# A change to a kernel

A Trainium2 kernel in raw Bass. Each change is traced through the code before it is run; then its result is given, and at the end why.

## The inputs

From the reference program:

~~~python
D_MODEL = 1024
BATCH = 1
SEQ = 2048
DEPTH = 1
SSM_HEADS = 16
SSM_HEAD_DIM = 64
SSM_INNER = SSM_HEADS * SSM_HEAD_DIM
SSM_GROUPS = 4
SSM_HEADS_PER_GROUP = SSM_HEADS // SSM_GROUPS
SSM_STATE = 128
SSM_CONV = 4
SSM_CHUNK = 128
SSM_CONV_DIM = SSM_INNER + 2 * SSM_GROUPS * SSM_STATE
ATTN_HEAD_DIM = 64
ATTN_SLOTS = 8
ATTN_PATTERNS = ((128, 1), (512, 4), (2048, 16))
ATTN_GROUPS = len(ATTN_PATTERNS)
ATTN_Q_WIDTH = ATTN_GROUPS * ATTN_SLOTS * ATTN_HEAD_DIM
ATTN_KV_WIDTH = ATTN_SLOTS * ATTN_HEAD_DIM
ATTN_BLOCK = 128
SC_WIDTH = 512
SC_CONV = 3
N_BRANCH = 3
NORM_EPS = 1e-6
SPLITS = (
    SSM_INNER,
    SSM_CONV_DIM,
    SSM_HEADS,
    ATTN_Q_WIDTH,
    ATTN_KV_WIDTH,
    ATTN_KV_WIDTH,
    ATTN_KV_WIDTH,
    SC_WIDTH,
    SC_WIDTH,
    SC_WIDTH,
    SC_WIDTH,
    N_BRANCH * D_MODEL,
)
IN_WIDTH = sum(SPLITS)
SPLIT_OFFSETS = tuple(int(o) for o in np.cumsum(SPLITS)[:-1])
kernel_name = "hybrid_ssd_dilated_attn_shortconv"
def setup_inputs(seed: int = 0) -> dict:
    key = jax.random.key(seed)
    ks = jax.random.split(key, 16)
    def nrm(k, shape, scale):
        return jax.random.normal(k, shape, jnp.float32) * scale
    x = nrm(ks[0], (BATCH, SEQ, D_MODEL), 1.0)
    norm_pre = 1.0 + nrm(ks[1], (DEPTH, D_MODEL), 0.05)
    norm_post = 1.0 + nrm(ks[2], (DEPTH, D_MODEL), 0.05)
    w_in = nrm(ks[3], (DEPTH, D_MODEL, IN_WIDTH), D_MODEL ** -0.5)
    ssm_conv_w = nrm(ks[4], (DEPTH, SSM_CONV, SSM_CONV_DIM), SSM_CONV ** -0.5)
    ssm_conv_b = nrm(ks[5], (DEPTH, SSM_CONV_DIM), 0.01)
    dt0 = jnp.exp(jax.random.uniform(ks[6], (DEPTH, SSM_HEADS), jnp.float32,
                                     math.log(1e-3), math.log(1e-1)))
    dt_bias = dt0 + jnp.log(-jnp.expm1(-dt0))
    a_log = jnp.log(jax.random.uniform(ks[7], (DEPTH, SSM_HEADS), jnp.float32, 1.0, 16.0))
    d_skip = 1.0 + nrm(ks[8], (DEPTH, SSM_HEADS), 0.05)
    ssm_norm = 1.0 + nrm(ks[9], (DEPTH, SSM_INNER), 0.05)
    sc_conv_w = nrm(ks[10], (DEPTH, SC_CONV, SC_WIDTH), SC_CONV ** -0.5)
    p_ssm = nrm(ks[11], (DEPTH, SSM_INNER, D_MODEL), SSM_INNER ** -0.5)
    p_attn = nrm(ks[12], (DEPTH, ATTN_KV_WIDTH, D_MODEL), ATTN_KV_WIDTH ** -0.5)
    p_sc = nrm(ks[13], (DEPTH, SC_WIDTH, D_MODEL), SC_WIDTH ** -0.5)
    w_out = nrm(ks[14], (DEPTH, D_MODEL, D_MODEL), D_MODEL ** -0.5)
    return {"x": x, "norm_pre": norm_pre, "norm_post": norm_post, "w_in": w_in,
            "ssm_conv_w": ssm_conv_w, "ssm_conv_b": ssm_conv_b, "dt_bias": dt_bias,
            "a_log": a_log, "d_skip": d_skip, "ssm_norm": ssm_norm, "sc_conv_w": sc_conv_w,
            "p_ssm": p_ssm, "p_attn": p_attn, "p_sc": p_sc, "w_out": w_out}
def setup_inputs(seed=0):
    import zlib
    import numpy as np
    out = dict(_drawn_inputs(seed))
    spreads = {}
    factors = {'ssm_conv_b': 6.037, 'd_skip': 9.164}
    for name, (base, spread) in spreads.items():
        noise = np.random.default_rng([zlib.crc32(name.encode()), seed]).standard_normal(out[name].shape)
        drawn = base * np.exp(spread * noise) if base else spread * noise
        out[name] = __import__('jax').numpy.asarray(drawn.astype(out[name].dtype))
    for name, factor in factors.items():
        out[name] = (out[name] * factor).astype(out[name].dtype)
    return out
~~~

## The kernel

This version passes the check below. Parts that the changes do not touch are left out, as marked.

~~~python
import itertools
from contextlib import ExitStack
import concourse.bass as bass
from concourse import mybir
F32 = mybir.dt.float32
F32R = mybir.dt.float32r
ALU = mybir.AluOpType
ACT = mybir.ActivationFunctionType
P = 128
SEQ, DM = 2048, 1024
KC = DM // P
TILES = SEQ // P
BANK = 512
# ... lines 14 to 16 left out
HALF = SEQ // 2
# ... lines 18 to 20 left out
PAIR = 2 * HDIM
# ... lines 22 to 35 left out
class Scope:
# ... lines 37 to 41 left out
    def ps(self, name, shape, dt=F32):
        return self.stack.enter_context(self.nc.psum_tensor(name, shape, dt))
    def sem(self, name):
        return self.stack.enter_context(self.nc.semaphore(name))
# ... lines 46 to 94 left out
def projection_stage(nc, w, d, kept, wt, v, v_all, ident, eps, spare):
    BPREP, TSTEP, DT, CHAIN = 1, 9, (41, 44), 46
    with ExitStack() as stack:
# ... lines 98 to 112 left out
        acc = s.ps("p_acc", [P, 8, BANK])
        raw = [wt["raw"][:, 0], wt["raw"][:, 1], raw_b[:, 0], raw_b[:, 1]]
        w_hi, w_lo = wt["w_hi"], wt["w_lo"]
        work = wt["work"][:].rearrange("p a n -> p (a n)")
# ... lines 117 to 142 left out
        sums_made, first_hi, hi_made, w_made, prod = (
            cleared("p_" + n) for n in ("sums_r", "first_hi", "hi_r", "w_made", "prod"))
        p1_made, mixed_in = cleared("p_p1_r"), cleared("p_sums_r2")
        stored = cleared_sems("p_stored", 4)
# ... lines 147 to 149 left out
        summed, std_made, rstd_made, scaled, turned = (
# ... lines 151 to 182 left out
        with nc.Block() as block:
# ... lines 184 to 319 left out
            def _(pool):
# ... lines 321 to 326 left out
                def lo(u, k):
                    pool.wait_ge(hi_made, PRODUCTS * (u - 1) + k + 1)
                    tt(w_lo[:, k], weight(u, k), w_hi[:, k], ALU.subtract).then_inc(w_made, 1)
# ... lines 330 to 338 left out
                def first_set():
                    a11, a12, a21, a22 = (raw[m][:, 4 * k:4 * k + 4].rearrange("p c n -> p (c n)")
                                          for m in range(2) for k in range(2))
                    def split(k):
# ... lines 343 to 385 left out
            def _(pe):
# ... lines 387 to 411 left out
                for u in range(NSETS):
                    half = SETS[u][2]
                    for k in range(PRODUCTS):
# ... lines 415 to 432 left out
                        for c in range(4):
                            hi, lo = (x[:, k, c * P:(c + 1) * P] for x in (w_hi, w_lo))
# ... lines 435 to 831 left out
def ssd_gates_stage(nc, w, d, h, wt, v, ident, eps, spare, first):
    PAIRS, UNITS, ITEMS = TILES // 2, 3 * DM // P, 6
    raw = wt["raw"]
    w_hi, w_lo = (wt[n][:].rearrange("p k n -> p (k n)")[:, :3 * DM].rearrange("p (s c n) -> p s c n", s=3, c=KC)
                  for n in ("w_hi", "w_lo"))
    dt, cs, ecs, elast, wdec, tri, dskip = (v[n] for n in ("dt", "cs", "ecs", "elast", "wdec", "tri", "dskip"))
    with ExitStack() as stack:
# ... lines 839 to 856 left out
        acc = s.ps("s_acc", [P, BANK])
# ... lines 858 to 863 left out
        xdt_ready, xdec_ready, squared, std_made, rstd_made, yn_made, out_made = (
            s.sem(n) for n in ("s_xdt_r", "s_xdec_r", "s_sq_r", "s_std_r", "s_rstd_r", "s_yn_r",
                               "s_out_r"))
        stored, carried = s.sem("s_stored"), s.sem("s_carried")
        raw_loaded, w_hi_made, g_stored = s.sem("s_raw_loaded"), s.sem("s_whi_r"), s.sems("s_g_stored", 2)
# ... lines 869 to 878 left out
        w_made = s.sem("s_w_made")
# ... lines 880 to 885 left out
        with nc.Block() as block:
            @block.sync
            def _(sp):
# ... lines 889 to 905 left out
                def chunks(i, last):
                    for k in range(2):
# ... lines 908 to 923 left out
                        if last and k:
# ... lines 925 to 927 left out
                            sp.dma_start(spare[:, SEQ:].bitcast(F32), d["qs"][4, 0]).then_inc(first["q1"], 16)
                        store_item(i, 3 * k + 2)
                        sp.wait_ge(out_taken, c + 2)
                        sp.dma_start(d["y_ssm"][:, :, bass.ds(c * P, P)].rearrange("b p t -> p b t"), y_out[:]
                                     ).then_inc(stored, 16)
# ... lines 933 to 938 left out
                sp.wait_ge(stored, 16 * TILES + 16)
                for j in range(2):
                    sp.wait_ge(g_stored[j], 16 * UNITS + 16)
            @block.gpsimd
            def _(pool):
                def split(u, slot):
                    pool.wait_ge(raw_loaded, 16 * u - 16)
                    wait_alone(pool, item_made, 2 * u, carried)
                    pool.tensor_copy(w_hi[:, slot], raw[:, 0]).then_inc(w_hi_made, 1)
                    pool.wait_ge(w_hi_made, u)
                    pool.tensor_tensor(w_lo[:, slot], raw[:, 0], w_hi[:, slot], ALU.subtract).then_inc(w_made, 1)
# ... lines 950 to 977 left out
            def _(pe):
# ... lines 979 to 982 left out
                with pe.Fori(0, PAIRS) as i:
                    for k in range(2):
                        c = 2 * i + k
                        b_t, c_t = xbc_t[:, k, 8:12], xbc_t[:, k, 12:16]
                        def gates(half):
                            j, part = 3 * k + half // 2, half % 2
                            slot = (j // 2 + 2) % 3
                            if part == 0:
                                if j % 2 == 0:
                                    pe.wait_ge(w_made, 3 * i + j // 2 + 1)
                                pe.wait_ge(item_taken, ITEMS * i + j + 1)
                            for b in range(4 * part, 4 * part + 4):
                                hi, lo = (h[:, 2 * (j % 2) + b // 4, q, b % 4] for q in range(2))
# ... lines 996 to 1052 left out
            def _(act):
# ... lines 1054 to 1056 left out
                act.sem_inc(stored, 16)
                act.sem_inc(item_taken, 1)
                act.sem_inc(loaded[0], 16)
                act.activation(w_hi[:, 0], raw[:, 0], ACT.Copy).then_inc(w_hi_made, 1)
# ... lines 1061 to 1076 left out
                def chunks(i, last_pair):
                    for k in range(2):
                        c = 2 * i + k
                        def take_item(j):
                            act.wait_ge(item_made, ITEMS * i + j + 5)
                            act.wait_ge(g_stored[j % 2], 48 * i + 16 * (j // 2) + 16)
                            act.activation(g_out[:, j % 2], acc[:], ACT.Copy).then_inc(item_taken, 1)
# ... lines 1084 to 1099 left out
                        last.then_inc(squared, 1)
                        act.wait_ge(squared, c + 1)
                        act.activation(std[:], ss[:], ACT.Sqrt, bias=eps[:], scale=1.0 / GW).then_inc(std_made, 1)
# ... lines 1103 to 1106 left out
                        act.wait_ge(stored, 16 * c + 16)
# ... lines 1108 to 1114 left out
            def _(dve):
# ... lines 1116 to 1118 left out
                dve.sem_inc(w_made, 1)
                dve.wait_ge(w_hi_made, 1)
                dve.tensor_tensor(w_lo[:, 0], raw[:, 0], w_hi[:, 0].bitcast(F32), ALU.subtract).then_inc(w_made, 1)
                dve.wait_ge(norm_loaded, 16)
                tt, stt = dve.tensor_tensor, dve.scalar_tensor_tensor
                with dve.Fori(0, PAIRS) as i:
                    for k in range(2):
                        c = 2 * i + k
                        dve.wait_ge(cb_ready, c + 1)
                        tt(cbm[:], ps_m[:, BANK:].rearrange("p (g l) -> p g l", l=P),
                           tri[:].unsqueeze(1).to_broadcast([P, GROUPS, P]), ALU.mult).then_inc(cbm_ready, 1)
                        dve.wait_ge(cbm_ready, c + 1)
                        def combine(g):
                            dve.wait_ge(decay_made, 4 * c + g + 3)
                            dve.wait_ge(y_made, 4 * c + g + 7)
                            tt(mix[:, g % 2], fall[:, g % 2], cbm[:, g].unsqueeze(1).to_broadcast([P, 4, P]),
                               ALU.mult).then_inc(mix_made, 1)
                        def take(g):
                            at = slice(g * GW, (g + 1) * GW)
                            dve.wait_ge(y_made, 4 * c + g + 9)
                            tt(heads(y[:, at]), heads(ps_y[:, g % 2, 1]), spread(ecs[:, bass.ds(c * HEADS + 4 * g, 4)], 4),
                               ALU.mult).then_inc(yo_ready, 1)
                            dve.wait_ge(yo_ready, 4 * c + g + 1)
                            tt(y[:, at], ps_y[:, g % 2, 0], y[:, at], ALU.add).then_inc(y_taken, 1)
# ... lines 1143 to 1152 left out
                        tt(y[:], y[:], xd[:], ALU.add).then_inc(skip_added, 1)
                        dve.wait_ge(skip_added, c + 1)
                        dve.wait_ge(z_transposed, c + 1)
                        tt(yg[:], ps_x[:], y[:], ALU.mult).then_inc(gated, 1)
                        dve.wait_ge(sdec_ready, c + 1)
                        dve.wait_ge(update_made, c + 2)
                        tt(state[:], ps_m[:], sdec[:], ALU.add).then_inc(state_made, 1)
                        dve.wait_ge(std_made, c + 1)
                        dve.reciprocal(rstd[:], std[:]).then_inc(rstd_made, 1)
                        dve.wait_ge(rstd_made, c + 1)
                        for g in range(GROUPS):
                            at = slice(g * GW, (g + 1) * GW)
                            last = stt(yn[:, at], yg[:, at], rstd[:, g:g + 1], norm_b[:, at], ALU.mult, ALU.mult)
                        last.then_inc(yn_made, 1)
def load_first_block(sp, w, d, raw, y_lo, loaded):
    for c in range(8):
        sp.dma_start(y_lo[c].bitcast(F32), d["y_ssm"][c, :, :HALF]).then_inc(loaded, 16)
    for p, at, n in (("p_ssm", 0, 8), ("p_sc", 8, 4)):
        sp.dma_start(raw[:, at:at + n], w[p][0, :, :P].rearrange("(c p) n -> p c n", p=P)).then_inc(loaded, 16)
def load_weights_of(sp, w, raw, m, branches, loaded):
    for br in branches:
        _, p, at, n = BRANCHES[br]
        sp.dma_start(raw[:, at:at + n], w[p][0, :, m * P:(m + 1) * P].rearrange("(c p) n -> p c n", p=P)
# ... lines 1176 to 1182 stand in the diff
def attention_stage(nc, w, d, ident, raw, y_lo, work, spare, first, split, att_all, handed, att_stored):
    NB, PAIRS = TILES, SLOTS // 2
    dil = [x[1] for x in PATTERNS]
    blocks = [[(r, n) for r in range(x) for n in range(SEQ // x // P)] for x in dil]
    steps = [(g, sl, b) for sl in range(2) for g in range(3) for b in range(0, NB, 2)]
    NS, NV = len(steps), 12
    SPAN = NB // 2
    ALL = NS * PAIRS
    FIRST = NV // 3
# ... lines 1192 to 1199 left out
    with ExitStack() as stack:
        s = Scope(nc, stack)
        q_s = [spare[:, :SEQ], spare[:, SEQ:], s.sb("a_q", [P, SEQ], F32R)[:]]
# ... lines 1203 to 1231 left out
        stored = att_stored
# ... lines 1233 to 1246 left out
        def evacuate(eng, parity, copy, j):
# ... lines 1248 to 1251 left out
            if width(g, b) == width(g, b + 1) == 2 * P:
                copy(probs_t[:, j % 4], ps_t[:, n % 4]).then_inc(t_taken[parity], 1)
            elif width(g, b + 1) == P:
                copy(probs_t[:, j % 4, 1::2], ps_t[:, n % 4, 1::2]).then_inc(t_taken[parity], 1)
            else:
                copy(probs_t[:, j % 4, 1:], ps_t[:, n % 4, 1:]).then_inc(t_taken[parity], 1)
# ... lines 1258 to 1280 left out
        def split_lo(pool, unit, sl):
            pool.wait_ge(k_hi_made, unit + FIRST)
            pool.tensor_tensor(k_lo[:, sl], k_raw, k_hi[:, sl].bitcast(F32), ALU.subtract).then_inc(k_made, 1)
# ... lines 1284 to 1291 left out
        with nc.Block() as block:
            @block.sync
            def _(sp):
# ... lines 1295 to 1300 left out
                def store(i, g):
                    sp.wait_ge(o_taken, 24 * i + 12 + 4 * g + 6)
                    to = d["att"][g, :, i:i + 1]
                    for r in range(stores[g]):
                        if g == 1:
                            n = NB // dil[1]
                            sp.dma_start(to.rearrange("(n p r) o q -> r p n (o q)", p=P, r=dil[1])[r],
                                         att[g][:, r * n:(r + 1) * n]
                                         ).then_inc(stored[g], 16)
                        else:
                            order = "(n p) o q -> p n (o q)" if g == 0 else "(p n) o q -> p n (o q)"
                            sp.dma_start(to.rearrange(order, p=P), att[g]
                                         ).then_inc(stored[g], 16)
                def load_ahead():
# ... lines 1315 to 1317 left out
                    for c in range(4):
                        sp.dma_start(first_sc(work, c), d["y_sc"][c, :, :HALF]).then_inc(handed["sc_loaded"], 16)
                    sp.wait_ge(handed["w"], 1)
# ... lines 1321 to 1339 left out
                sp.wait_ge(stored[0], 16 * stores[0] * (PAIRS + 1))
            @block.gpsimd
            def _(pool):
# ... lines 1343 to 1363 left out
                pool.wait_ge(handed["w_hi"], 1)
                pool.tensor_tensor(next_w_lo, raw[:, :FIRST_W], next_w_hi.bitcast(F32), ALU.subtract).then_inc(handed["w"], 1)
                for c in range(FIRST_Y):
                    pool.wait_ge(handed["y_hi"], c + 1)
                    pool.tensor_tensor(y_lo[c], y_lo[c].bitcast(F32), first_y_hi(spare, c).bitcast(F32), ALU.subtract
                                       ).then_inc(handed["y0"], 1)
# ... lines 1370 to 1447 left out
            def _(act):
                act.sem_inc(exped, 4)
                act.sem_inc(t_taken[1], 2)
                copy = lambda to, of: act.activation(to, of, ACT.Copy)
# ... lines 1452 to 1455 left out
                for j in range(ALL + 2):
# ... lines 1457 to 1469 left out
                    if j == ALL - 20:
                        act.wait_ge(next_loaded, 160)
                        act.wait_ge(s_made, NS + NS // 2 * (2 * PAIRS - 1))
                        copy(next_w_hi, raw[:, :FIRST_W]).then_inc(handed["w_hi"], 1)
                    if j in y_at:
                        c = y_at[j]
                        act.wait_ge(s_made, scored(2 * PAIRS, c * HALF // SEQ))
                        copy(first_y_hi(spare, c), y_lo[c].bitcast(F32)).then_inc(handed["y_hi"], 1)
# ... lines 1478 to 1482 left out
            def _(dve):
# ... lines 1484 to 1486 left out
                for g in range(3):
                    dve.sem_inc(stored[g], 16 * stores[g])
# ... lines 1489 to 1494 left out
                for j in range(ALL + 5):
                    if j < ALL:
                        g, sl, b = steps[j % NS]
                        if j % SPAN == 0:
                            dve.wait_ge(stored[g], 16 * stores[g] * (j // NS + 1))
                        dve.wait_ge(exped, j + 1)
                        dve.wait_ge(s_made, j + 1 + NS)
                        for e in range(2):
                            n = width(g, b + e)
                            last = dve.tensor_tensor_reduce(
                                out=scores[:, j % 4, e, 2 * P - n:], in0=ps_s[:, j % 2, e, 2 * P - n:],
                                in1=bands[g][:, 2 * P - n:], scale=-HDIM ** -0.5, scalar=-NEG, op0=ALU.add, op1=ALU.min,
                                accum_out=att[g][:, b + e, 2 * OUT_W + sl:2 * OUT_W + sl + 1])
                        last.then_inc(masked, 1)
                    if j in v_at and turn_of["v", *v_at[j]] % 2 == 0:
                        evacuate_v(dve, 0, dve.tensor_copy, v_at[j])
                    if 2 <= j < ALL + 2 and turn_of["p", j - 2] % 2 == 0:
                        evacuate(dve, 0, dve.tensor_copy, j - 2)
                    if j >= 6 and j % 2 == 0:
                        grp = j // 2 - 3
                        g, sl, b = steps[2 * grp % NS]
                        dve.wait_ge(o_made, 2 * grp + 6)
                        dve.tensor_copy(att[g][:, b:b + 4, sl * OUT_W:(sl + 1) * OUT_W], ps_o[:, grp % 2, :, :OUT_W]
# ... lines 1518 to 1525 stand in the diff
        y_hi_of_rest, y_lo_of_rest = s.sb("b_yhi", [P, 12, HALF], F32R), s.sb("b_ylo", [P, 8, HALF], F32R)
        y_hi = [first_y_hi(spare, c) for c in range(FIRST_Y)] + [y_hi_of_rest[:, c] for c in range(12)]
        w_hi, w_lo = (x[:].rearrange("p k (c n) -> p k c n", n=P) for x in split_keys)
        att = att_all[:, :N_ATT].rearrange("p (t g a q) -> p t g a q", t=2, g=3, q=PAIR + 4)
        g_t = att_all[:, N_ATT:N_ATT + N_GT].rearrange("p (q t) -> p q t", t=2 * P)
        flat = work[:].rearrange("p k t -> p (k t)")
        gate = flat[:, :3 * HALF].rearrange("p (b t) -> p b t", b=3)
        total = [flat[:, 3 * HALF:], total_odd[:]]
        top = s.sb("b_top", [P, 2, SLOTS])
# ... lines 1535 to 1546 stand in the diff
        y_loaded = s.sems("b_y_loaded", 8)
        gate_loaded, gate_made, acc_made = (s.sems("b_" + n, 3) for n in ("gate_loaded", "gate_r", "acc_r"))
        partial_loaded, raw_loaded = s.sems("b_partial_loaded", 2), handed["raw_loaded"]
        w_hi_made, w_made, y_hi_made, y0_made = (handed[n] for n in ("w_hi", "w", "y_hi", "y0"))
        y1_made, share_made = s.sem("b_y1_r"), s.sem("b_share_r")
        w_first_hi, w_first_made = s.sem("b_wfirst_hi"), s.sem("b_wfirst_r")
        turned = s.sem("b_turned")
        gated = s.sem("b_gated")
        ya_made = s.sem("b_ya_r")
        y_stored = s.sem("b_y_stored")
        summed = s.sem("b_summed")
# ... lines 1558 to 1577 left out
        with nc.Block() as block:
            @block.sync
            def _(sp):
                def load_weights(first, u, branches=None):
                    m = u - (0 if first == 0 else LATE if first < SECOND else SECOND)
                    for br, (_, p, at, n) in enumerate(BRANCHES):
                        if branches is not None and br not in branches:
                            continue
                        if chunks_of(first).start <= at < chunks_of(first).stop:
                            sp.wait_ge(w_made, LATE if first == LATE else LATE + 2 + br if branches is not None else u)
# ... lines 1588 to 1590 left out
                def load_gate(lane, br, m, half):
                    block_of = (0, 2, 1)[br]
                    sp.dma_start(gate[:, lane], d["gates"][bass.ds(NM * block_of + m, 1), :, half * HALF:(half + 1) * HALF
                                                           ].rearrange("o p t -> p (o t)")).then_inc(gate_loaded[lane], 16)
                def load_y(br):
                    y, _, at, n = BRANCHES[br]
                    for c in range(n):
                        sp.dma_start(y_raw[at + c], d[y][c, :, HALF:]).then_inc(y_loaded[(at + c) // 2], 16)
# ... lines 1599 to 1610 left out
                def load_late(u):
                    k = u % 2
                    sp.wait_ge(summed, max(u, LATE + 1))
                    load_gate(k, 2, u - LATE, 0)
                    sp.wait_ge(stored[k], 16 * (u // 2) + 16)
                    sp.dma_start(total[k], total_of(u - LATE, 0)).then_inc(partial_loaded[k], 16)
                for g, stores in enumerate((1, PATTERNS[1][1], 1)):
                    sp.wait_ge(att_stored[g], 16 * stores * (SLOTS // 2 + 1))
                load_att(0)
                for u in range(SECOND):
# ... lines 1621 to 1628 left out
                    for lane, br in lanes(u, k) if merging else ():
                        if u == 0:
                            sp.wait_ge(y0_made, FIRST_SC + lane + 1)
                        sp.wait_ge(summed, u + 1 if u < LATE else max(9, 2 * u - (7 if lane == 2 else 8)))
# ... lines 1633 to 1646 left out
                    if u == SECOND - 1:
                        sp.wait_ge(acc_made[0], SECOND - 2)
# ... lines 1649 to 1655 left out
                    elif FULL <= u < SECOND - 1:
                        load_att(pair + 1)
                    elif u == SECOND - 1:
                        sp.wait_ge(acc_made[1], SECOND - 2)
                        load_y(1)
                        sp.wait_ge(acc_made[2], SECOND - FULL)
                        sp.wait_ge(y_stored, 16 * 4 + 16)
                        load_y(2)
                    sp.wait_ge(summed, u + 2 if u < FULL else 2 * u - 5)
                    sp.dma_start(total_of(m, 0), total[k]).then_inc(stored[k], 16)
                def second_half(i, last):
                    for k in range(2):
                        u = SECOND + 2 * i + k
                        for lane, br in lanes(SECOND, k):
                            sp.wait_ge(summed, 2 * u - (7 if lane == 2 else 8))
# ... lines 1671 to 1676 stand in the diff
                    second_half(i, False)
                for k in range(2):
                    sp.wait_ge(stored[k], 16 * (SECOND // 2) + 16)
                sp.wait_ge(y_stored, 16 * (SECOND - FULL) + 16)
# ... lines 1681 to 1688 stand in the diff
                pool.sem_inc(ya_made, 1)
                pool.sem_inc(w_first_made, 1)
                tt = pool.tensor_tensor
                def split(u, k, at):
                    if at.start == 0:
                        first = slice(0, SSM_N)
                        pool.wait_ge(w_first_hi, whole_unit(u) + 1 if isinstance(u, int) else u - 3)
                        tt(w_lo[:, k, first], raw[:, first], w_hi[:, k, first].bitcast(F32), ALU.subtract
                           ).then_inc(w_first_made, 1)
                        at = slice(SSM_N, at.stop)
                    pool.wait_ge(w_hi_made, u + 1)
                    tt(w_lo[:, k, at], raw_of(u if at.start == 12 else 0, at), w_hi[:, k, at].bitcast(F32), ALU.subtract
                       ).then_inc(w_made, 1)
                def weigh(pair):
                    window = lambda g: halves(0, g)
                    pool.wait_ge(ex_scaled, pair + 1)
                    tt(halves(0, 2), halves(0, 2), share(0, 2), ALU.mult).then_inc(part2_made, 1)
                    pool.wait_ge(part_made, 2 * pair + 1)
                    tt(window(0), window(0), window(1), ALU.add).then_inc(o_half, 1)
                    pool.wait_ge(o_half, pair + 1)
                    pool.wait_ge(part2_made, pair + 1)
                    tt(whole(0), window(0), window(2), ALU.add).then_inc(o_made, 1)
# ... lines 1711 to 1724 left out
            def _(act):
                for k in range(2):
                    act.sem_inc(stored[k], 16)
                act.sem_inc(y_stored, 16)
                act.sem_inc(w_first_hi, 1)
                copy = lambda to, of: act.activation(to, of, ACT.Copy)
                def hi_of_y(chunks):
                    for c in chunks:
                        act.wait_ge(y_loaded[c // 2], 32)
                        copy(y_hi[c], y_raw[c]).then_inc(y_hi_made, 1)
                def split(u, k, at, raw_at):
# ... lines 1736 to 1740 left out
                    if not isinstance(u, int) or v >= FULL:
                        act.wait_ge(acc_made[2], v - FULL + 1)
                    elif v >= LATE:
                        act.wait_ge(acc_made[v % 2], v // 2 + 3)
                    elif v >= 0:
                        act.wait_ge(acc_made[1], v + 1)
                    if at.start == 0:
                        first = slice(0, SSM_N)
                        copy(w_hi[:, k, first], raw[:, first]).then_inc(w_first_hi, 1)
                        act.wait_ge(raw_loaded[1], raw_at[1])
                        at = slice(SSM_N, at.stop)
                    copy(w_hi[:, k, at], raw_of(u if at.start == 12 else 0, at)).then_inc(w_hi_made, 1)
# ... lines 1753 to 1763 left out
                def gates(u, use):
                    for lane, _ in use:
                        n = use_of(lane, u)
                        act.wait_ge(gate_loaded[lane], 16 * n + 16)
                        act.activation(gate[:, lane], gate[:, lane], ACT.Sigmoid).then_inc(gate_made[lane], 1)
                for c in range(FIRST_Y, SSM_N):
                    copy(y_hi[c], y_raw[c]).then_inc(y_hi_made, 1)
                for u in range(SECOND):
                    split(u + 1, (u + 1) % 2, chunks_of(u + 1), [raw_count(u + 1, part) for part in range(2)])
                    if u == 0:
                        act.wait_ge(handed["sc_loaded"], 64)
                        for c in sc_raw:
                            copy(y_hi[c], sc_raw[c]).then_inc(y_hi_made, 1)
# ... lines 1777 to 1779 left out
                    elif u == FULL - 1:
# ... lines 1781 to 1784 left out
                act.wait_ge(acc_made[0], SECOND - 2)
                hi_of_y(range(SSM_N))
                act.wait_ge(acc_made[1], SECOND - 2)
                hi_of_y(range(SSM_N, 12))
                act.wait_ge(acc_made[2], SECOND - FULL)
                hi_of_y(range(12, 16))
                with act.Fori(0, NM // 2 - 1) as i:
                    for k in range(2):
                        u = SECOND + 2 * i + k
                        split(u + 1, 1 - k, chunks_of(SECOND), [16 * u - 48, 32 * u - 144])
                        gates(u, lanes(SECOND, k))
# ... lines 1796 to 1801 stand in the diff
                def products(u, k, first):
                    if first != LATE:
                        pe.wait_ge(w_first_made, u + 1 if first < LATE else u - 3)
                    for lane, br in lanes(first, k):
                        _, _, at, n = BRANCHES[br]
                        if at:
                            pe.wait_ge(w_made, u + 1)
                        pe.wait_ge(acc_taken[lane], use_of(lane, u, first) + 1)
                        steps = [(c, t) for c in range(at, at + n) for t in range(2)]
                        for c, t in sorted(steps, key=lambda x: x[1]) if first == LATE else steps:
                            if first == LATE and c == at:
                                pe.wait_ge(ya_made, 2 * t + 3)
                            if first in (0, SECOND) and t == 0:
                                pe.wait_ge(y1_made if first else y0_made, c + 1)
                            span = slice(t * BANK, (t + 1) * BANK)
                            to = acc[:, lane, span]
                            pe.matmul(to, w_hi[:, k, c], y_hi[c][:, span], start=c == at, stop=False)
                            pe.matmul(to, w_hi[:, k, c], y_lo[c][:, span], start=False, stop=False)
                            last = pe.matmul(to, w_lo[:, k, c], y_hi[c][:, span], start=False, stop=c == at + n - 1)
                        last.then_inc(acc_made[lane], 1)
# ... lines 1822 to 1835 left out
            def _(dve):
                dve.sem_inc(gated, 1)
                dve.sem_inc(summed, 1)
                for lane in range(3):
                    dve.sem_inc(acc_taken[lane], 1)
                tt = dve.tensor_tensor
                def weigh(pair):
# ... lines 1843 to 1865 left out
                    tt(ex[:], ex[:], den[:].unsqueeze(2).to_broadcast([P, 2, 3, SLOTS]), ALU.mult).then_inc(ex_scaled, 1)
                def add_windows(pair):
# ... lines 1868 to 1875 left out
                    tt(window(0), window(0), window(1), ALU.add).then_inc(o1_half, 1)
                    dve.wait_ge(o1_half, pair + 1)
                    tt(whole(1), window(0), window(2), ALU.add).then_inc(o1_made, 1)
                def gate_attention(pair):
                    dve.wait_ge(turned, pair + 2)
                    dve.wait_ge(g_loaded, 16 * (pair + 1))
                    tt(g_t, ps[:], g_t, ALU.mult).then_inc(gated, 1)
# ... lines 1883 to 1885 left out
                def gate_lane(lane, n):
                    dve.wait_ge(acc_made[lane], n + 1)
                    dve.wait_ge(gate_made[lane], n + 1)
                    tt(gate[:, lane], acc[:, lane], gate[:, lane], ALU.mult).then_inc(acc_taken[lane], 1)
                def add_first(n, k, use):
                    dve.wait_ge(stored[k], 16 * use + 16)
                    dve.wait_ge(acc_taken[0], n + 2)
                    dve.wait_ge(acc_taken[1], n + 2)
                    tt(total[k], gate[:, 0], gate[:, 1], ALU.add).then_inc(summed, 1)
                def add_attention(k, lane, n):
                    dve.wait_ge(acc_taken[lane], n + 2)
                    tt(total[k], total[k], gate[:, lane], ALU.add).then_inc(summed, 1)
# ... lines 1898 to 1902 left out
                for u in range(SECOND):
# ... lines 1904 to 1911 left out
                    if not merging:
                        n = use_of(k, u)
                        if u == FULL - 1:
                            weigh(LATE)
                        gate_lane(k, n)
                        dve.wait_ge(partial_loaded[k], 16 * ((u - LATE) // 2 + 1))
                        add_attention(k, k, n)
                        continue
                    gate_lane(0, use_of(0, u))
                    gate_attention(pair)
                    gate_lane(1, use_of(1, u))
                    add_first(use_of(1, u), k, u // 2)
                    if u == SECOND - 1:
                        lo_of_y(range(SSM_N), 12, y1_made)
                    if u >= FULL:
                        gate_lane(2, use_of(2, u))
# ... lines 1928 to 1966 stand in the diff
        y_free = s.sem("o_y_free")
        stored = s.sems("o_stored", 2)
        with nc.Block() as block:
            @block.sync
            def _(sp):
                def load_m(c, k):
                    sp.wait_ge(m_made, c + 1)
                    sp.dma_start(m_raw[k], d["merged"][:, :, bass.ds(c * P, P)].rearrange("b p t -> p b t")
                                 ).then_inc(m_loaded[k], 16)
                def load_x(c, k):
# ... lines 1977 to 1991 stand in the diff
            def _(act):
                def hi(c, k, use):
                    act.wait_ge(m_loaded[k], 16 * use + 16)
                    act.wait_ge(acc_made, c + 1)
                    act.activation(m_hi[:, k], m_raw[k], ACT.Copy).then_inc(m_hi_made, 1)
                def finish(c, k):
                    act.wait_ge(acc_made, c + 3)
                    act.activation(sq[:, k], acc[:, k], ACT.Square, accum_out=ss[:, k:k + 1]).then_inc(squared, 1)
# ... lines 2000 to 2007 stand in the diff
                    for k in range(2):
                        hi(2 * i + k + 1, 1 - k, i + k)
                        finish(2 * i + k, k)
                hi(TILES - 1, 1, TILES // 2 - 1)
                finish(TILES - 2, 0)
                finish(TILES - 1, 1)
            @block.gpsimd
            def _(pool):
                pool.sem_inc(y_free, 2)
                with pool.Fori(0, TILES // 2) as i:
                    for k in range(2):
                        c = 2 * i + k
                        pool.wait_ge(y_made, c + 3)
                        pool.dma_start(out[0, bass.ds(c * P, P), :], y[:, k]).then_inc(stored[k], 16)
                        pool.wait_ge(stored[k], 16 * i + 16)
                        pool.sem_inc(y_free, 1)
            @block.tensor
            def _(pe):
                pe.sem_inc(acc_made, 2)
                def product(c, k):
                    pe.wait_ge(m_made, c + 3)
                    pe.wait_ge(acc_taken, c + 1)
                    for b in range(KC):
                        pe.wait_ge(w_made, b + 1)
# ... lines 2032 to 2037 left out
                    last.then_inc(acc_made, 1)
                with pe.Fori(0, TILES // 2) as i:
# ... lines 2040 to 2042 left out
            def _(dve):
                dve.sem_inc(m_made, 2)
                dve.sem_inc(acc_taken, 2)
                dve.sem_inc(y_made, 2)
                def lo(c, k):
                    dve.wait_ge(m_hi_made, c + 1)
                    dve.tensor_tensor(m_lo[:, k], m_raw[k], m_hi[:, k].bitcast(F32), ALU.subtract).then_inc(m_made, 1)
                def finish(c, k, use):
                    dve.wait_ge(std_made, c + 1)
                    dve.reciprocal(rstd[:, k:k + 1], std[:, k:k + 1]).then_inc(rstd_made, 1)
                    dve.wait_ge(rstd_made, c + 1)
                    dve.wait_ge(y_free, c + 1)
                    dve.scalar_tensor_tensor(y[:, k], acc[:, k], rstd[:, k:k + 1], w_post[:], ALU.mult, ALU.mult
                                             ).then_inc(acc_taken, 1)
# ... lines 2057 to 2064 stand in the diff
                with dve.Fori(0, TILES // 2 - 1) as i:
                    for k in range(2):
                        lo(2 * i + k + 1, 1 - k)
                        finish(2 * i + k, k, i)
                lo(TILES - 1, 1)
                finish(TILES - 2, 0, TILES // 2 - 1)
                finish(TILES - 1, 1, TILES // 2 - 1)
def build(nc, w, out):
    def scratch(name, shape):
        return nc.dram_tensor(name, shape, F32, kind="Internal").ap()
    d = {"h": scratch("s_h", [4, P, 4 * BANK]), "t": scratch("s_t", [4, P, 4 * BANK]), "z": scratch("s_z", [SSM // P, P, SEQ]),
         "xbc": scratch("s_xbc", [16, P, SEQ]), "qs": scratch("s_qs", [12, 2, P, SEQ]),
         "cs": scratch("s_cs", [TILES, HEADS, P]),
         "kv": scratch("s_kv", [8, P, SEQ]),
         "g": scratch("s_g", [4, P, SEQ]), "y_sc": scratch("s_ysc", [4, P, SEQ]),
         "gates": scratch("s_gates", [24, P, SEQ]), "y_ssm": scratch("s_yssm", [8, P, SEQ]),
         "att": scratch("s_att", [3, SEQ, SLOTS // 2, PAIR + 4]),
         "y_attn": scratch("s_yattn", [4, P, SEQ]), "merged": scratch("s_merged", [8, P, SEQ])}
    with ExitStack() as stack:
        s = Scope(nc, stack)
        ident = s.sb("ident", [P, P])
        eps = s.sb("eps", [P, 1])
        work, spare = s.sb("work", [P, 2, SEQ]), s.sb("spare", [P, 2 * SEQ], F32R)
        first = {n: s.sem("first_" + n + "_loaded") for n in ("v", "k", "q0", "q1")}
        with ExitStack() as inner:
            k = Scope(nc, inner)
            kept = k.sb("h_kept", [P, 4, 2, 4, BANK], F32R)
            wt = {"raw": k.sb("raw", [P, 2, KC, P]), "w_hi": k.sb("w_hi", [P, PRODUCTS, BANK], F32R),
                  "w_lo": k.sb("w_lo", [P, PRODUCTS, BANK], F32R), "work": work}
            v_all = k.sb("v_all", [P, 6 * TILES * HEADS])
            v = {n: v_all[:, j * TILES * HEADS:(j + 1) * TILES * HEADS]
# ... lines 2096 to 2098 left out
            projection_stage(nc, w, d, kept, wt, v, v_all, ident, eps, spare)
            ssd_gates_stage(nc, w, d, kept, wt, v, ident, eps, spare, first)
        with ExitStack() as inner:
            k = Scope(nc, inner)
            raw = k.sb("b_raw", [P, 16, P])
            y_lo = k.sb("b_ylo_ssd", [P, 8, HALF], F32R)
            y_lo = [y_lo[:, c] for c in range(8)]
            split = [k.sb("key_hi", [P, 2, SEQ], F32R), k.sb("key_lo", [P, 2, SEQ], F32R)]
            att_all = k.sb("att_all", [P, 2 * TILES * (PAIR + 4)])
            handed = {n: k.sem("handed_" + n) for n in ("w_hi", "w", "y_hi", "y0", "sc_loaded")}
            handed["raw_loaded"] = k.sems("handed_raw_loaded", 2)
            att_stored, stored = k.sems("att_stored", 3), k.sems("total_stored", 2)
# ... lines 2111 to 2119 stand in the diff
    import numpy as np
    import concourse.bacc as bacc
    from concourse.bass_utils import run_bass_kernel_spmd
    nc = bacc.Bacc("TRN2", target_bir_lowering=False, num_devices=1)
    arrays = {name: np.ascontiguousarray(inputs[name]) for name in INS}
    w = {name: nc.dram_tensor(name, a.shape, F32, kind="ExternalInput").ap() for name, a in arrays.items()}
    out = nc.dram_tensor("out", (1, SEQ, DM), F32, kind="ExternalOutput").ap()
    build(nc, w, out)
    return run_bass_kernel_spmd(nc, [arrays], core_ids=[0]).results[0]["out"]
~~~

## The check

Each version is built for the chip and then run in the instruction-level simulator with its race detector on. The run must end, and the outputs must be finite and agree with the reference within bounds. A version can fail by a data race, a semaphore race, a deadlock, NaN or inf, wrong values, a read of memory that it has not written, or a refusal by the build. The simulator fills memory that was never written with NaN and refuses most reads of bytes that still belong to an earlier tile. The race detector takes semaphore waits and drains, with what follows from them, as order. Queue order serves between TensorE's matmuls and transposes, except in the row-tile case below; on another engine it does not order a compute instruction's write after an earlier compute instruction's read, whatever the distance. It also counts as data races, when nothing orders them, two engines on one PSUM bank and 32-partition quadrant, reads included; two matmuls from different row tiles of one tiling mode into one bank and quadrant; and two Pool instructions in which different Q7 cores both read or both write the same 16 partitions, the cores being counted from each operand's start partition. A wait on an engine's compute instruction covers its earlier compute instructions. Most reads of SBUF or PSUM bytes last written under another tensor's name are refused, padding included.

## Change 1, to the kernel above

~~~diff
--- before.py
+++ after.py
@@ -1176,7 +1176,7 @@
                      ).then_inc(loaded[at > 0], 16)
 def first_sc(work, c):
     return work[:].rearrange("p k t -> p (k t)")[:, c * HALF:(c + 1) * HALF]
-FIRST_Y, FIRST_W, W_AHEAD = 4, 12, 3
+FIRST_Y, FIRST_W, W_AHEAD, W_SPLIT = 4, 12, 5, 3
 N_ATT, N_GT = 2 * 3 * (SLOTS // 2) * (PAIR + 4), KV // P * 2 * P
 def first_y_hi(spare, c):
     return spare[:, c * HALF:(c + 1) * HALF]
@@ -1518,8 +1518,8 @@
                                         ).then_inc(o_taken, 1)
 FIRST_SC = 8
 BRANCHES = [("y_ssm", "p_ssm", 0, 8), ("y_sc", "p_sc", 8, 4), ("y_attn", "p_attn", 12, 4)]
-def merge_branches_stage(nc, w, d, ident, raw, y_lo_of_ssd, work, spare, split_keys, att_all, total_odd, handed,
-                         att_stored, stored, out_ahead):
+def merge_branches_stage(nc, w, d, ident, raw, y_lo_of_ssd, work, spare, split_keys, att_all, total_odd, acc,
+                         handed, att_stored, stored, out_ahead, parts):
     NM, UNITS, LATE, FULL, SECOND, SSM_N = DM // P, 20, 4, 8, 12, 8
     with ExitStack() as stack:
         s = Scope(nc, stack)
@@ -1535,12 +1535,11 @@
         low = s.sb("b_low", [P, 2, 3, SLOTS])
         ex = s.sb("b_ex", [P, 2, 3, SLOTS])
         den = s.sb("b_den", [P, 2, SLOTS])
-        acc = s.ps("b_acc", [P, 3, HALF])
         ps = s.ps("b_ps", [P, KV // P, 2 * P])
         y_lo = y_lo_of_ssd + [y_lo_of_rest[:, c] for c in range(8)]
         y_raw = [lo.bitcast(F32) for lo in y_lo]
         sc_raw = {FIRST_SC + c: first_sc(work, c) for c in range(4)}
-        w_ahead = [att_all[:, c * HALF:(c + 1) * HALF] for c in range(W_AHEAD)]
+        ow_hi, ow_raw, m_raw, m_hi, m_lo = output_buffers(raw, work, spare, split_keys, att_all)
         att_loaded, g_loaded, low_made, ex_made, step, ex_scaled, part_made, part2_made, o_half, o_made, ya_hi_made = (
             s.sem("b_" + n) for n in ("att_loaded", "g_loaded", "low_r", "ex_r", "step", "exs_r", "part_r", "part2_r",
                                       "ohalf_r", "o_r", "yahi_r"))
@@ -1671,6 +1670,11 @@
                             load_gate(lane, br, 2 * i + k, 1)
                         if not last:
                             load_weights(SECOND, u + 2)
+                        elif k:
+                            sp.wait_ge(w_made, UNITS)
+                            for c in range(W_SPLIT, W_AHEAD):
+                                sp.dma_start(ow_raw[c], w["w_out"][0, c * P:(c + 1) * P, :]).then_inc(out_ahead[1 + c], 16)
+                            break
                         sp.wait_ge(summed, 2 * u - 5)
                         sp.dma_start(total_of(2 * i + k, 1), total[k]).then_inc(stored[k], 16)
                 with sp.Fori(0, NM // 2 - 1) as i:
@@ -1681,8 +1685,8 @@
                 sp.dma_start(g_t.rearrange("p q t -> p (q t)").rearrange("p (b n) -> p b n", n=P),
                              d["merged"][:, :, :P].rearrange("b p t -> p b t")).then_inc(out_ahead[0], 16)
                 sp.wait_ge(turned, SECOND - FULL + LATE + 1)
-                for c in range(W_AHEAD):
-                    sp.dma_start(w_ahead[c], w["w_out"][0, c * P:(c + 1) * P, :]).then_inc(out_ahead[1 + c], 16)
+                for c in range(W_SPLIT):
+                    sp.dma_start(ow_raw[c], w["w_out"][0, c * P:(c + 1) * P, :]).then_inc(out_ahead[1 + c], 16)
                 second_half(NM // 2 - 1, True)
             @block.gpsimd
             def _(pool):
@@ -1796,6 +1800,12 @@
                 split(UNITS - 1, 1, chunks_of(SECOND), [raw_count(UNITS - 1, part) for part in range(2)])
                 for u in range(UNITS - 2, UNITS):
                     gates(u, lanes(SECOND, 0))
+                act.wait_ge(out_ahead[0], 16)
+                act.wait_ge(acc_made[0], UNITS - 2)
+                copy(m_hi[:, 0], m_raw[0]).then_inc(parts["m_hi"], 1)
+                for c in range(W_SPLIT):
+                    act.wait_ge(out_ahead[1 + c], 16)
+                    copy(ow_hi[c], ow_raw[c]).then_inc(parts["w_hi"], 1)
             @block.tensor
             def _(pe):
                 pe.sem_inc(turned, 1)
@@ -1928,39 +1938,58 @@
                         dve.wait_ge(summed, 2 * u - 6)
                         add_attention(k, 2, use_of(2, u))
                 lo_of_y(range(SSM_N, 16), 12, y1_made)
-                with dve.Fori(0, NM // 2) as i:
+                def second_unit(i, k):
+                    u = SECOND + 2 * i + k
+                    for lane in range(2):
+                        gate_lane(lane, use_of(lane, u))
+                    add_first(use_of(1, u), k, SECOND // 2 + i)
+                    gate_lane(2, use_of(2, u))
+                    dve.wait_ge(summed, 2 * u - 6)
+                    add_attention(k, 2, use_of(2, u))
+                def lo_of_w(c):
+                    dve.wait_ge(parts["w_hi"], c + 1)
+                    tt(y_lo[c], ow_raw[c], ow_hi[c].bitcast(F32), ALU.subtract).then_inc(parts["w"], 1)
+                with dve.Fori(0, NM // 2 - 1) as i:
                     for k in range(2):
-                        u = SECOND + 2 * i + k
-                        for lane in range(2):
-                            gate_lane(lane, use_of(lane, u))
-                        add_first(use_of(1, u), k, SECOND // 2 + i)
-                        gate_lane(2, use_of(2, u))
-                        dve.wait_ge(summed, 2 * u - 6)
-                        add_attention(k, 2, use_of(2, u))
+                        second_unit(i, k)
+                second_unit(NM // 2 - 1, 0)
+                u = UNITS - 1
+                gate_lane(0, use_of(0, u))
+                dve.wait_ge(parts["m_hi"], 1)
+                tt(m_lo[:, 0], m_raw[0], m_hi[:, 0].bitcast(F32), ALU.subtract).then_inc(parts["m"], 1)
+                lo_of_w(0)
+                gate_lane(1, use_of(1, u))
+                add_first(use_of(1, u), 1, UNITS // 2 - 1)
+                for c in range(1, W_SPLIT):
+                    lo_of_w(c)
 def use_of(lane, u, first=None):
     first = first if first is not None else u if isinstance(u, int) else 12
     return u if first < 4 else 4 + (u - 4) // 2 if first < 8 else u - 8 if lane == 2 else u - 2
-def output_stage(nc, w, d, out, eps, raw, y_lo, work, spare, split, att_all, total_stored, out_ahead):
+def output_buffers(raw, work, spare, split, att_all):
+    w_hi = [split[c // 4][:].rearrange("p k (c n) -> p (k c) n", n=DM)[:, c % 4] for c in range(KC)]
+    in_raw, in_work = raw[:].rearrange("p c n -> p (c n)"), work[:].rearrange("p k t -> p (k t)")
+    w_raw = ([att_all[:, c * DM:(c + 1) * DM] for c in range(W_SPLIT)] + [in_raw[:, c * DM:(c + 1) * DM] for c in range(2)]
+             + [in_work[:, c * DM:(c + 1) * DM] for c in range(3)])
+    m_raw = [x.rearrange("p (b n) -> p b n", n=P) for x in (att_all[:, N_ATT:N_ATT + N_GT], in_work[:, 3 * DM:])]
+    m_hi, m_lo = (spare[:, k * SEQ:(k + 1) * SEQ].rearrange("p (k b n) -> p k b n", k=2, n=P) for k in range(2))
+    return w_hi, w_raw, m_raw, m_hi, m_lo
+def output_stage(nc, w, d, out, eps, raw, y_lo, work, spare, split, att_all, total_odd, b_acc, total_stored, out_ahead,
+                 parts):
     with ExitStack() as stack:
         s = Scope(nc, stack)
-        w_hi = [split[c // 4][:].rearrange("p k (c n) -> p (k c) n", n=DM)[:, c % 4] for c in range(KC)]
+        w_hi, w_raw, m_raw, m_hi, m_lo = output_buffers(raw, work, spare, split, att_all)
         w_lo = y_lo
-        in_raw, in_work = raw[:].rearrange("p c n -> p (c n)"), work[:].rearrange("p k t -> p (k t)")
-        w_raw = ([att_all[:, c * DM:(c + 1) * DM] for c in range(W_AHEAD)] + [in_raw[:, c * DM:(c + 1) * DM] for c in range(2)]
-                 + [in_work[:, c * DM:(c + 1) * DM] for c in range(3)])
-        m_raw = [x.rearrange("p (b n) -> p b n", n=P) for x in (att_all[:, N_ATT:N_ATT + N_GT], in_work[:, 3 * DM:])]
-        m_hi, m_lo = (spare[:, k * SEQ:(k + 1) * SEQ].rearrange("p (k b n) -> p k b n", k=2, n=P) for k in range(2))
+        last_gate = work[:].rearrange("p k t -> p (k t)")[:, 2 * HALF:3 * HALF]
         x_sb = s.sb("o_x", [P, 2, DM])
         w_post = s.sb("o_wpost", [P, DM])
         sq = s.sb("o_sq", [P, 2, DM])
         ss, std, rstd = (s.sb(n, [P, 2]) for n in ("o_ss", "o_std", "o_rstd"))
         y = s.sb("o_y", [P, 2, DM])
-        acc = s.ps("o_acc", [P, 2, DM])
+        acc = b_acc[:, :2]
         w_loaded, post_loaded = out_ahead[1:] + s.sems("o_w_loaded", KC - W_AHEAD), s.sem("o_post_loaded")
         m_loaded, x_loaded = [out_ahead[0], s.sem("o_m_loaded")], s.sems("o_x_loaded", 2)
-        w_hi_made, w_made = s.sem("o_whi_r"), s.sem("o_w_made")
-        m_hi_made, squared, std_made, rstd_made = (s.sem("o_" + n) for n in ("mhi_r", "sq_r", "std_r", "rstd_r"))
-        m_made = s.sem("o_m_made")
+        w_hi_made, w_made, m_hi_made, m_made = (parts[n] for n in ("w_hi", "w", "m_hi", "m"))
+        squared, std_made, rstd_made, last_summed = (s.sem("o_" + n) for n in ("sq_r", "std_r", "rstd_r", "last_summed"))
         acc_made = s.sem("o_acc_made")
         acc_taken = s.sem("o_acc_taken")
         y_made = s.sem("o_y_made")
@@ -1977,15 +2006,19 @@
                     sp.wait_ge(y_made, c + 1)
                     sp.dma_start(x_sb[:, k], w["x"][0, bass.ds(c * P, P), :]).then_inc(x_loaded[k], 16)
                 for c in range(W_AHEAD, KC):
+                    if c == KC - 1:
+                        sp.wait_ge(last_summed, 1)
                     sp.dma_start(w_raw[c], w["w_out"][0, c * P:(c + 1) * P, :]).then_inc(w_loaded[c], 16)
+                load_m(1, 1)
+                sp.wait_ge(last_summed, 2)
+                sp.dma_start(d["merged"][KC - 1, :, HALF:], total_odd[:]).then_inc(total_stored[1], 16)
                 sp.dma_start(w_post[:], w["norm_post"][0:1, :].to_broadcast([P, DM])).then_inc(post_loaded, 16)
                 for k in range(2):
                     sp.wait_ge(total_stored[k], 16 * (20 // 2) + 16)
                 with sp.Fori(0, TILES // 2 - 1) as i:
                     for k in range(2):
-                        load_m(2 * i + k + 1, 1 - k)
                         load_x(2 * i + k, k)
-                load_m(TILES - 1, 1)
+                        load_m(2 * i + k + 2, k)
                 load_x(TILES - 2, 0)
                 load_x(TILES - 1, 1)
             @block.scalar
@@ -2000,8 +2033,7 @@
                     act.wait_ge(squared, c + 1)
                     act.activation(std[:, k:k + 1], ss[:, k:k + 1], ACT.Sqrt, bias=eps[:], scale=1.0 / DM
                                    ).then_inc(std_made, 1)
-                hi(0, 0, 0)
-                for c in range(KC):
+                for c in range(W_SPLIT, KC):
                     act.wait_ge(w_loaded[c], 16)
                     act.activation(w_hi[c], w_raw[c], ACT.Copy).then_inc(w_hi_made, 1)
                 with act.Fori(0, TILES // 2 - 1) as i:
@@ -2057,8 +2089,10 @@
                     dve.wait_ge(acc_taken, c + 3)
                     dve.wait_ge(x_loaded[k], 16 * use + 16)
                     dve.tensor_tensor(y[:, k], y[:, k], x_sb[:, k], ALU.add).then_inc(y_made, 1)
-                lo(0, 0)
-                for c in range(KC):
+                dve.tensor_tensor(last_gate, b_acc[:, 2], last_gate, ALU.mult).then_inc(last_summed, 1)
+                dve.wait_ge(last_summed, 1)
+                dve.tensor_tensor(total_odd[:], total_odd[:], last_gate, ALU.add).then_inc(last_summed, 1)
+                for c in range(W_SPLIT, KC):
                     dve.wait_ge(w_hi_made, c + 1)
                     dve.tensor_tensor(w_lo[c], w_raw[c], w_hi[c].bitcast(F32), ALU.subtract).then_inc(w_made, 1)
                 dve.wait_ge(post_loaded, 16)
@@ -2111,9 +2145,12 @@
             total_odd = k.sb("total_odd", [P, HALF])
             out_ahead = [k.sem("m_ahead_loaded")] + k.sems("w_ahead_loaded", W_AHEAD)
             attention_stage(nc, w, d, ident, raw, y_lo, work, spare, first, split, att_all, handed, att_stored)
-            merge_branches_stage(nc, w, d, ident, raw, y_lo, work, spare, split, att_all, total_odd, handed, att_stored,
-                                 stored, out_ahead)
-            output_stage(nc, w, d, out, eps, raw, y_lo, work, spare, split, att_all, stored, out_ahead)
+            acc = k.ps("b_acc", [P, 3, HALF])
+            parts = {n: k.sem("first_parts_" + n) for n in ("m_hi", "m", "w_hi", "w")}
+            merge_branches_stage(nc, w, d, ident, raw, y_lo, work, spare, split, att_all, total_odd, acc, handed,
+                                 att_stored, stored, out_ahead, parts)
+            output_stage(nc, w, d, out, eps, raw, y_lo, work, spare, split, att_all, total_odd, acc, stored, out_ahead,
+                         parts)
 INS = ("x", "norm_pre", "norm_post", "w_in", "ssm_conv_w", "ssm_conv_b", "dt_bias", "a_log", "d_skip", "ssm_norm",
        "sc_conv_w", "p_ssm", "p_attn", "p_sc", "w_out")
 def kernel(**inputs):
~~~

### Trace

1. The diff, hunk by hunk.
 - Constants: `W_AHEAD` goes 3 to 5; new `W_SPLIT = 3`.
 - Merge stage signature: takes `acc` and `parts`; `b_acc` (PSUM, [P, 3, HALF]) is no longer allocated inside it.
 - `w_ahead` becomes views from `output_buffers`: `ow_hi`, `ow_raw`, `m_raw`, `m_hi`, `m_lo`.
 - SP `second_half`: on the last trip with k = 1, a wait `w_made >= UNITS`, loads of `ow_raw[3..4]` into `raw`, then `break`.
 - SP: `ow_raw[0..2]` loads into `att_all`.
 - ACT tail: `m_hi[:, 0]` and `ow_hi[0..2]`.
 - DVE tail: the final pair is peeled; unit 19 leaves out lane 2 and its add, and adds `m_lo` and three `lo_of_w`.
 - Output stage: `acc = b_acc[:, :2]`, semaphores from `parts`, `last_gate`, `last_summed`, last store on SP, loops starting at `W_SPLIT`.
 - Driver: `acc` and `parts` allocated in the outer scope.

2. PSUM space. `b_acc` is 3 × 1024 × 4 = 12 KiB, six banks; `ps` is 4 × 256 × 4 = 4 KiB, two banks; 16 KiB in all, as before. `attention_stage` runs before `k.ps("b_acc")`, so its PSUM is released. The output stage now allocates none. This closes. SBUF grows by nothing: the new names are views.

3. Views. `ow_raw[0..2]` covers `att_all` columns 0..3071. `att_all` holds 2·16·132 = 4224 columns; `N_ATT` is 2·3·4·132 = 3168 and `N_GT` is 4·256 = 1024, total 4192. `m_raw[0]` is columns 3168..4191, disjoint from 0..3071. `ow_raw[3]` and `[4]` are `raw` columns 0..2047, all 16 chunks of 128. `ow_raw[5..7]` are `work` columns 0..3071, and `m_raw[1]` is 3072..4095. `last_gate` is `work` 2048..3071, which is lane 2 of `gate` and also `ow_raw[7]`. `total[0]` is `work` 3072..4095, the same bytes as `m_raw[1]`. `total[1]` is `total_odd`.

4. The `ow_raw[3..4]` loads overwrite `raw`. When has the merge finished reading it? The last split is for unit 19: ACT copies it to `w_hi`, Pool subtracts into `w_lo` with `w_made` +1. The Pool increments by unit: `w_made` counts splits; `pe.wait_ge(w_made, u + 1)` for unit u shows that unit 19 is covered at 20 = `UNITS`. Pool waits for ACT's `w_hi_made` before the last read of `raw`, the one that raises `w_made`, so both readers are behind. The load with branches has a differing bound (`LATE + 2 + br`), yet PE's u + 1 wait fixes the count at 20 after unit 19. Closes. The `break` leaves the k loop before `sp.wait_ge(summed, 2 * u - 5)` and the store of `total[1]`, which the output stage replaces.

5. Are there enough out_ahead semaphores? `out_ahead` has 1 + 5 entries; `out_ahead[1 + c]` for c = 3, 4 is index 4, 5. `w_loaded = out_ahead[1:] + 3` gives eight. Closes.

6. ACT writes `m_hi[:, 0]`, which is in `spare` columns 0..1023 (k = 0 of the [k=2, b=8, n=128] view). `spare` columns 0..4095 are `y_hi[0..3]`, lane 0 chunks. `m_hi` spans 0..2047 (chunks 0 and 1), `m_lo` 2048..4095 (chunks 2 and 3). Lane 0 of unit 19 reads them last. ACT waits `acc_made[0] >= UNITS - 2 = 18`. `use_of(0, 19)` = 17, and `gate_lane` waits `acc_made >= n + 1 = 18`; so unit 19's lane-0 product is done. No seed of `acc_made` is needed, as n = 0 waits 1. DVE writes `m_lo[:, 0]` after `gate_lane(0, 17)` has waited 18. Closes.

7. ACT writes `ow_hi[0..2]`, in `split[0]` = `split_keys[0]`, which is the merge's `w_hi`, a [P, 2 (k), 2048] array. `w_hi[:, k]` holds 16 chunks of 128, 2048 columns. `ow_hi[0..1]` are k = 0, `ow_hi[2..3]` are k = 1: `ow_hi[2]` is columns 0..1023 of k = 1, chunks 0..7. Unit 19 uses k = 1; unit 18 uses k = 0. `ow_hi[0]`, `[1]` overwrite k = 0, all lanes of unit 18. PE runs in order, so `acc_made[0] >= 18` (unit 19 lane 0) covers unit 18's products in all lanes if lane 0 is first in unit 19. `lanes(SECOND, k)` is left out; DVE's order is 0, 1, 2, and if lane 0 is issued first, the PE's earlier instructions are covered. `ow_hi[2]` covers unit 19's chunks 0..7, lane 0 only (`at = 0, n = 8`), done. Pool reads `w_hi` for the split of unit 19, before PE's product through `w_made`. `W_SPLIT = 3` is exactly the bound: `ow_hi[3]` would hit chunks 8..15. Closes.

8. DVE `lo_of_w(c)` writes `y_lo[c]`, c = 0..2. In the merge `y_lo` is `y_lo_of_ssd` plus the rest, so `y_lo[0..2]` are lane 0 chunks of the driver's list, the same views as the output's `w_lo`. PE read them last in unit 19 lane 0, and `lo_of_w(0)` follows `gate_lane(0, 17)`. Closes. The float32r data of the matmul is written through F32R outputs; operands match the previous forms.

9. Loads before ACT's copies. `m_raw[0]` in `att_all` is loaded by SP under `out_ahead[0]`; what it reads is `d["merged"][:, :, :P]`, columns 0..127 of all eight blocks, so first halves only. SP waits on `stored` before (16·(SECOND//2)+16). Unchanged. ACT waits `out_ahead[0] >= 16` then writes; `ow_raw` loads wait for `turned`, unchanged.

10. Deadlock question: ACT's tail sits after `gates(19)`, which waits `gate_loaded`. SP's gate loads for unit 19 wait `summed >= 2u - 7/8` at u = 19: 30 or 31. What does DVE produce? `summed` is seeded 1. Unit u's `add_attention` waits `2u - 6`, met by its `add_first`. For u = 19, `add_first` gives 32; so after unit 18, `summed` = 31. The gate waits of 31 and 30 are met by unit 18. DVE in unit 19 then waits `parts["m_hi"] >= 1`, which ACT gives after `acc_made[0] >= 18` from PE. PE's unit 19 lane 0 waits `acc_taken[0] >= use_of + 1 = 18`: seed 1 plus 17 takes through n = 16 (unit 18). Met. PE lanes 1 and 2 likewise need unit 18. `lo_of_w(0)` needs `out_ahead[1]`, from SP before `second_half`. No cycle.

11. SP's order on the last trip: k = 0 does gates for u = 18, `load_weights(SECOND, u + 2)` only if not last, and `elif k` is false; then waits `summed >= 31` and stores `total[0]`. k = 1 loads gates for 19, waits `w_made >= 20`, loads `raw`, breaks. Pool's unit-19 split does not depend on those. ACT's `split(UNITS - 1)` precedes. Closes.

12. `add_first(use_of(1, u), 1, UNITS // 2 - 1)`: use = 9, waits `stored[1] >= 160`. Old: `SECOND // 2 + i` = 6 + 3 = 9. Equal. The `total[1]` store of unit 17 satisfies 16 (seed) + 9·16 = 160. `acc_taken[1] >= 19` waits for its own lane gate. Closes. The add reads gate lanes 0 and 1 and writes `total_odd`.

13. Block boundary: lane 2 of unit 19. PE writes `b_acc[:, 2]` with `acc_made[2]`, ACT applies Sigmoid with `gate_made[2]`. The merge block then ends. DVE in the output stage does `last_gate = b_acc[:, 2] * last_gate` with no wait on these. Does the end of a block order engines? `h_kept` is handed over this way, `att` by explicit semaphores. In the passing version the output stage's `hi(0, 0, 0)` wrote `spare` after the merge with only `m_loaded` and `acc_made` of its own (seeded 2), so it needed the block's end to order PE. The DVE reads here depend on the same. One PSUM tensor input, one SBUF: legal.

14. `total_odd` add: `last_summed` 1 then 2. It reads `total_odd` written in the merge by DVE without a wait on `summed`; block boundary again. SP waits `last_summed >= 2`, stores to `merged[7, :, HALF:]`, `total_stored[1]` += 16. The final wait is 16·10 + 16 = 176: seed 16 plus ten stores of k = 1 units. The tenth is this one. Closes.

15. SP `load_m(1, 1)` comes before that store: `m_made >= 2` is met by seed 2. It reads `merged` columns 128..255, first half; written by units with half 0. First-half stores were waited for before `out_ahead[0]`. Its destination `m_raw[1]` is `total[0]`, `work` 3072..4095. Unit 18's store of `total[0]` reads those bytes as a DMA. Is it complete? SP issued it with `stored[0]`, and the output waits `total_stored[0] >= 176` only after `load_m(1, 1)`.

16. Is that pair ordered otherwise? The store of `total[0]` is issued by SP after `summed >= 31`; after it SP loads unit 19's gates, waits `w_made >= 20`, loads `raw`. No wait on `stored[0] >= 176` in the merge: DVE's `add_first(k=0)` for unit 18 waited 160. In the old code the first `load_m(1, 0+1)` stood in the Fori after `for k in range(2): sp.wait_ge(total_stored[k], ...)`, so the read was finished. Now the load writes bytes that an unfinished DMA may still be reading. The Trainium skill's DMA page states that two DMAs through the same engine are not ordered except that a later descriptor's completion implies earlier reading within one queue of one engine; nothing orders across the 16 engines. Does the block's end drain DMAs? The old code put its `total_stored` waits in the next stage precisely because the merge's end left stores in flight, with `stored` handed across. That handed semaphore indicates that a block end does not wait for DMA completion.

17. Could the reader be hidden by another chain? SP's waits `last_summed >= 1` and later `load_m` need DVE only. `w_made` needs Pool and PE's past. None depends on `stored[0]`. The write-after-read between the two DMAs is left unordered. Similarly `ow_raw[5..7]` loads write gate lanes 0, 1, 2: lanes 0 and 1 were consumed by DVE in the merge, lane 2 by `last_summed >= 1`. Those close; the `total[0]` bytes do not.

18. Remaining: the loop `load_x(2i + k, k)`, then `load_m(c + 2, k)` waits `m_made >= c + 3`, that is `lo(c)` done (seed 2 + c + 1), freeing `m_raw[k]`; last trip c = 13 loads m 15. Counts in `hi`: `hi(1, 1, 0)` needs `m_loaded[1] >= 16`. Chunks from column 1024 on are loaded at c + 2 >= 8, after the final `total_stored` waits. `load_x(0)` waits `y_made >= 1` from seed 2. PE product 0 needs `m_made >= 3` from the merge's `parts["m"]` plus seed 2. `w_hi_made` runs to 8, three from the merge. PE writes `acc[:, 0..1]`; DVE's `b_acc[:, 2]` is in other banks. These close.

19. Weighing. Values, counts and semaphores close. The one open place is `load_m(1, 1)` moved ahead of the `total_stored[0]` wait, onto the `work` bytes that unit 18's store may still be reading. A race detector that takes semaphore waits as order has none here. The forecast is a data race; what remains uncertain is whether same-queue DMA order or the block's end is taken as order.

Verdict before the run: it fails with a data race (chance of passing: 36 in 100).

### Result

The version failed with a data race.

~~~text
RaceCondition: Single-core race (core 0)
READ(work) without proper synchronization with prior op WRITE(work) that updates o_w_loaded2 to 16, but this READ only waited on o_w_loaded2 >= 0. The prior op is SDMA packets on HWDGE queue of SP (qSPDynamicHW) engines 0,1,2,3,4,5,6,7,8,9,10,11,12,13,14,15 (#810 on engine 0).
Prior Instruction I-24290 :  SP DMACopy wait:S[o_last_summed]>=1 out=[dt.float32@work_set+2048:[[4096, 128], [1, 1024]]] in=[dt.float32@w_out_set+917504:[[1024, 128], [1, 1024]]] queue=qSPDynamicHW mode=Copy oob_is_err=True cce_op=AluOpType.bypass single_packet=False ant_dge_precooked=True  update:S[o_w_loaded2]+=16
Current Instruction I-24596 : DVE TensorTensor wait:S[o_last_summed]>=1 out=[dt.float32@total_odd_set:[[1024, 128], [1, 1024]]] in=[dt.float32@total_odd_set:[[1024, 128], [1, 1024]], dt.float32@work_set+2048:[[4096, 128], [1, 1024]]] op=AluOpType.add  update:S[o_last_summed]++1
~~~

## Trying a fix

The prior operation is SP's load of `w_raw[7]`: SBUF `work` from 2048, 1024 columns, raising `o_w_loaded2`. The current one is DVE's add into `total_odd`, whose second input is the same bytes as `last_gate`. Both wait for `last_summed >= 1`, which the multiply gives, so the load may overwrite the gated product before the add reads it. The change's `sp.wait_ge(last_summed, 1)` counts one of two readers; step 17 wrongly accepted it. The load must wait for 2, which the add gives. Waiting at the load is right, since the add must not wait for weights. The same slip, reusing a buffer before its last reader, stands at `load_m(1, 1)`: unit 18's store reads `total[0]`, `work` from 3072, and that load needs `total_stored[0]` at 176.

~~~diff
--- before.py
+++ after.py
@@ -2008,8 +2008,8 @@
                 for c in range(W_AHEAD, KC):
                     if c == KC - 1:
-                        sp.wait_ge(last_summed, 1)
+                        sp.wait_ge(last_summed, 2)
                     sp.dma_start(w_raw[c], w["w_out"][0, c * P:(c + 1) * P, :]).then_inc(w_loaded[c], 16)
+                sp.wait_ge(total_stored[0], 16 * (20 // 2) + 16)
                 load_m(1, 1)
-                sp.wait_ge(last_summed, 2)
                 sp.dma_start(d["merged"][KC - 1, :, HALF:], total_odd[:]).then_inc(total_stored[1], 16)
                 sp.dma_start(w_post[:], w["norm_post"][0:1, :].to_broadcast([P, DM])).then_inc(post_loaded, 16)
~~~

At `last_summed >= 2` both DVE reads of `last_gate` are over, and the same wait, earlier in SP's order, still covers the store of `total_odd`. Neither DVE instruction waits on SP, so no cycle arises. `total_stored[0]` reaches 16 + 10 * 16 = 176 from stores already issued in the merge, so that wait ends and orders unit 18's read before `load_m(1, 1)`. What remains is a later fault that the first one hid; the output stage's counts recount correctly, so passing is likely. Chance of passing: 86 in 100.

The patched version passed the check.

The run confirms that the wait for `last_summed >= 2` removes the reported race; it was not run on a chip. The added `total_stored[0]` wait was not tested alone. The cause's "The same slip", said of `load_m(1, 1)`, and its "that load needs `total_stored[0]` at 176" are too strong: within one ring a later packet's write already follows an earlier packet's read. Where that holds, the wait is more order than needed. It gives up the overlap of `load_m(1, 1)` with unit 18's store.

## Why change 1 failed

The rule comes from the code and the message: a write that refills a buffer must be ordered after the buffer's last read; here a wait for the count that the add raises gives that order. The Trainium skill adds that engines are unsynchronized and need semaphores. Before the change, unit 19's lane-2 add was in the merge block, so the block's end stood between it and the output stage's loads into `work`.

On a chip (not run), `w_out` rows could replace the gated values during the add, and `merged[7]` would be wrong in its second half.

The trace in hindsight. The outcome was reached by a wrong cause: the forecast named `load_m(1, 1)` against unit 18's store, while the run reported the `w_raw[7]` load against the add that reads `last_gate`.

Step 17 is false where it says of lane 2, by `last_summed >= 1`, "Those close". Step 14 had the two increments right ("`last_summed` 1 then 2") without applying them to the load. Step 19 is false where it calls `load_m(1, 1)` "the one open place".

Steps 16, 17 and 19 rest on an order that the runs do not settle: the failing run stopped at the other pair, and the patched version has a wait there. Step 17's "left unordered" overlooks that within one ring a later packet's write comes after an earlier packet's read. Both DMAs are on SP's queue and span 128 partitions, which the Trainium skill's DMA page says HWDGE splits over the engines by partition, so this order likely holds. Step 19's "has none here", of order that a race detector takes, is then unsupported.

Step 16's inference that a block's end leaves DMAs in flight was a guess, and step 7 rested on the left-out `lanes`. Step 7 also names the wrong count for Pool's read of chunks 0 to 7: lane 0 has `at` 0, so PE waits there for `w_first_made`, not `w_made`. That wait covers the read, so `ow_hi[2]` is still safe if lane 0 comes first.

To carry over. When a DMA reuses a buffer that a chain of instructions writes and then reads, check that the DMA is ordered after the last reader, for example by a wait for that reader's count, and not only after the writer.
